# A change to a kernel

A Trainium2 kernel in raw Bass. Each change is traced through the code before it is run; then its result is given, and at the end why.

## The inputs

From the reference program:

~~~python
D_MODEL = 1024
BATCH = 1
SEQ = 256
DEPTH = 1
DA_HEADS = 8
DA_HEAD_DIM = 64
DA_V_DIM = 2 * DA_HEAD_DIM
DA_QK_W = DA_HEADS * 2 * DA_HEAD_DIM
DA_V_W = DA_HEADS * DA_V_DIM
Q_BLOCK = 128
DIL_PAIRS = ((128, 1), (512, 4), (2048, 16))
DIL_HEADS_PER_GROUP = 4
DIL_HEADS = DIL_HEADS_PER_GROUP * len(DIL_PAIRS)
DIL_HEAD_DIM = 64
DIL_W = DIL_HEADS * DIL_HEAD_DIM
DIL_OUT_W = DIL_HEADS_PER_GROUP * DIL_HEAD_DIM
N_BRANCH = 2
IN_COLS = 2 * DA_QK_W + DA_V_W + 3 * DIL_W + N_BRANCH * D_MODEL
ROPE_THETA = 500000.0
ROT_DIM = 16
D_FF = 2816
EPS = 1e-6
NEG = -1e30
N_META = 16
D_HY = 512
HY_GROUPS = 8
HY_SHORT = 3
HY_EMB = 33
HY_BANDS = (HY_EMB - 1) // 2
HY_FFN = 64
HY_TARGET = 1e-2
HY_DECAY_HI = 0.3
HY_DECAY_LO = 1.5
D_RG = 1024
RG_HEADS = 8
RG_HEAD_DIM = D_RG // RG_HEADS
RG_CONV = 4
RG_C = 8.0
PEER_HEADS = 8
N_KEYS = 128
N_EXPERTS = N_KEYS * N_KEYS
D_KEY = 256
D_HALF = D_KEY // 2
PEER_TOPK = 16
PEER_CHUNK = 16
D_IN = 3 * D_HY + 2 * D_RG + 2 * D_MODEL
def setup_inputs(seed=0):
    out = dict(first_inputs(seed))
    for name, value in second_inputs(seed + 1).items():
        if name != "x":
            out[name + "_2"] = value
    return out
def setup_inputs(seed=0):
    import zlib
    import numpy as np
    out = dict(_drawn_inputs(seed))
    spreads = {}
    factors = {'g_final_2': 8.287,
     'g_mix_2': 2.815,
     'b_gate_2': 7.675,
     'hy_conv_b_2': 2.895,
     'hy_b1_2': 2.889,
     'hy_freq_2': 8.0,
     'rg_gate_b_2': 27.47,
     'g_ffn_2': 30.728,
     'rg_conv_b_2': 6.03}
    for name, (base, spread) in spreads.items():
        noise = np.random.default_rng([zlib.crc32(name.encode()), seed]).standard_normal(out[name].shape)
        drawn = base * np.exp(spread * noise) if base else spread * noise
        out[name] = __import__('jax').numpy.asarray(drawn.astype(out[name].dtype))
    for name, factor in factors.items():
        out[name] = (out[name] * factor).astype(out[name].dtype)
    return out
~~~

## The kernel

This version passes the check below. Parts that the changes do not touch are left out, as marked.

~~~python
import math
from contextlib import ExitStack
import numpy as np
import concourse.bass as bass
from concourse import mybir
F32 = mybir.dt.float32
F32R = mybir.dt.float32r
I32 = mybir.dt.int32
U32 = mybir.dt.uint32
ALU = mybir.AluOpType
ACT = mybir.ActivationFunctionType
AX = mybir.AxisListType
P = 128
D = 1024
KT = D // P
T = 256
NM = 16
L = T + NM
# ... lines 19 to 33 left out
RT = D // P
RG_C = 8.0
PH = 8
NK = 128
NA = 42
# ... lines 39 to 44 stand in the diff
STAGES = [
    ("ffn1", 3 * FT), ("qk", 28), ("va", KT), ("vd", KT), ("gates", 16), ("proj_b", 2), ("proj_a", 8),
    ("out1", 8), ("ffn2", 3 * FT), ("rgx", 8), ("hyena", 12), ("rggate", 4), ("rgg", 8), ("gl", 16),
    ("hyout", 4), ("rgout", 8), ("out2", 8), ("wq", 16), ("experts", 2 * NK),
]
START, N_CHUNKS = {}, 0
for _name, _n in STAGES:
    START[_name] = N_CHUNKS
    N_CHUNKS += _n
def _split_plan():
    by, hi, lo, before, slot = [], [], [], [], []
# ... lines 56 to 96 left out
NORMS = ["g_pre_ffn1", "g_post_ffn1", "g_pre_mix", "g_post_mix", "g_pre_ffn2", "g_post_ffn2", "g_mix_2",
# ... lines 98 to 104 left out
def build(nc, x_d, meta_d, pos_d, stream_d, cols_d, w1_d, w2_d, w3_d, zt_d, decay_d, dft_d, idft_d, mask_d, sq_d, keys_d, out_d):
    with ExitStack() as ctx:
        place = {}
        def sb(name, shape, dt=F32):
            place[name] = -(-nc.sbuf_base // 32) * 32
            return ctx.enter_context(nc.sbuf_tensor(name, shape, dt))
        def over(name, under, at, shape):
            return nc.alloc_sbuf_tensor_at(name, shape, dtype=F32R, offset=place[under] + 4 * at)
        def sem(name):
            return ctx.enter_context(nc.semaphore(name))
        ring = sb("ring", [P, NS, CW])
        x = sb("x", [P, KT, L])
        h = sb("h", [P, KT, L])
        sq = sb("sq", [P, KT, L])
        cols = sb("cols", [P, N_COLS])
# ... lines 120 to 126 stand in the diff
        arena = sb("arena", [P, NK * T])
        aux = sb("aux", [P, 6240])
        HI_AT, MORE_AT = NK * T - NW * CW, 14592
        main_hi = over("main_hi", "arena", HI_AT, [P, NW, CW])
        more_hi = over("more_hi", "arena", MORE_AT, [P, NW, CW])
        low_hi = over("low_hi", "arena", 0, [P, 2, CW])
        ring_lo = over("ring_lo", "ring", 0, [P, NS, CW])
        h_parts = over("h_hi", "sq", 0, [P, KT, L]), over("h_lo", "h", 0, [P, KT, L])
        VALUES_AT, MAPS_AT = 9472, 19712
        oa_parts = over("oa_parts", "arena", VALUES_AT, [P, 2, DA_H, T])
# ... lines 137 to 142 stand in the diff
        class Space:
            def __init__(self, base, at=0):
# ... lines 145 to 155 left out
        def col(name, n=0):
            at = COL[name] + n
            return cols[:, at:at + 1]
# ... lines 159 to 181 left out
        rope_c, rope_s = s.take(T), s.take(T)
# ... lines 183 to 185 left out
        first = s.at
        raw, rot = s.take(2, T), s.take(2, T)
        qk = s.take(28, T)
        va, vd = s.take(2, D), s.take(2, 3 * DIL_H * DH)
        sg = s.take(16, T)
# ... lines 191 to 221 left out
        pq = s.take(16, T)
# ... lines 223 to 239 left out
        chunk_done = sem("chunk_done")
        hi_ready = sem("hi_ready")
        lo_pool, lo_dve = sem("lo_pool"), sem("lo_dve")
        h_hi, h_lo = sem("h_hi"), sem("h_lo")
# ... lines 244 to 249 left out
        dve_step = sem("dve_step")
        act_step = sem("act_step")
# ... lines 252 to 257 stand in the diff
        loaded_part = [sem(f"loaded_part{n}") for n in range(KT // 2)]
        flt_pe, flt_arg, flt_sin, flt_k = sem("flt_pe"), sem("flt_arg"), sem("flt_sin"), sem("flt_k")
        lam_prod, lam_sum, lam_exp = sem("lam_prod"), sem("lam_sum"), sem("lam_exp")
# ... lines 261 to 263 left out
        raw_copied, swapped, qk_ready = sem("raw_copied"), sem("swapped"), sem("qk_ready")
        v_copied, gate_copied = sem("v_copied"), sem("gate_copied")
# ... lines 266 to 280 left out
        pq_copied, sc_out, sc_copied = sem("pq_copied"), sem("sc_out"), sem("sc_copied")
# ... lines 282 to 287 left out
        def acc(n):
            return ps[:, n // 2, (n % 2) * T:(n % 2 + 1) * T]
        def token_tiles(w):
            return ((P, slice(0, 2)), (NM, slice(2, 3)))[:1 if w == T else 2]
        def rstd(w):
            return ps[:, 7, 0:w]
        def gate_bank(n):
            return ps[:, 4 + n % 2 if n < DA_H else 7 if n == 14 else 6, 0:T]
        def real(buf, k):
            return buf[:, k, NM:L]
# ... lines 298 to 301 left out
        def hi_part(c):
            if c >= START["experts"]:
                return peer_hi[:, SLOT[c], :]
            if SLOT[c] >= 2 * NW:
# ... lines 306 to 312 stand in the diff
            return ps[:, (4, 5, 0, 1, 2, 3)[n % 6], :]
# ... lines 314 to 320 stand in the diff
            return i * step + n if step else n
        def expert_u(e):
# ... lines 323 to 329 left out
        def _(sp):
# ... lines 331 to 347 left out
        def _(pool):
# ... lines 349 to 394 left out
        def _(act_e):
            steps = [0]
            def link(ins):
                steps[0] += 1
                ins.then_inc(act_step, 1)
                act_e.wait_ge(act_step, steps[0])
# ... lines 401 to 406 left out
            def root(n, w, half=False):
                act_e.wait_ge(ssq_ready, n + 1)
                for p, c in token_tiles(w):
                    ins = A(root_t[0:p, c], ps[0:p, 6, c], ACT.Sqrt, scale=(4.0 if half else 1.0) / D, bias=(eps_half if half else eps_full)[0:p, :])
                ins.then_inc(std_ready, 1)
# ... lines 412 to 436 left out
            def hi_to(c):
                for n in range(todo[0], c + 1):
                    if BY[n]:
                        hi(n)
                todo[0] = c + 1
# ... lines 442 to 466 left out
            def ffn(f, base):
# ... lines 468 to 481 left out
                if f == 0:
                    act_e.wait_ge(rope_arg, 2)
                    A(rope_s, ang, ACT.Sin).then_inc(rope_sin, 1)
                    A(rope_c, angq, ACT.Sin).then_inc(rope_sin, 1)
# ... lines 486 to 496 left out
            act_e.dma_start(mask, mask_d).then_inc(loaded_mask, 16)
            sqrt_table()
# ... lines 499 to 515 stand in the diff
                act_e.wait_ge(chunk_done, START["qk"] + n + 1)
                if n >= 2:
                    act_e.wait_ge(swapped, n - 1)
                A(raw[:, n % 2, :], qk_bank(n)[:, 0:T], ACT.Copy).then_inc(raw_copied, 1)
                hi_to(START["qk"] + n + 5)
# ... lines 521 to 523 left out
            act_e.wait_ge(r_kept, 2)
            for b in range(4):
                A(va[:, b // 2, (b % 2) * 512:(b % 2 + 1) * 512], ps[:, b, :], ACT.Copy, scale=rstd_t[:, b // 2:b // 2 + 1]).then_inc(v_copied, 1)
            hi_to(START["gates"] + 2)
            def da_exps(hd):
# ... lines 529 to 531 left out
                for c in range(2):
                    for q in range(2):
                        A(da_p[:, hd % 2, 2 * c + q, :], ps[:, 2 * (hd % 2) + c, q * T:(q + 1) * T], ACT.Exp,
                          bias=small[:, 64 + 8 * (hd % 2) + 2 * c + q:65 + 8 * (hd % 2) + 2 * c + q], scale=DH ** -0.5,
                          accum_out=small[:, 80 + 8 * (hd % 2) + 2 * c + q:81 + 8 * (hd % 2) + 2 * c + q]).then_inc(da_exp, 1)
# ... lines 537 to 570 left out
            act_e.wait_ge(gate_copied, 13)
            A(sg[:, 0:13, :], sg[:, 0:13, :], ACT.Sigmoid).then_inc(sg_ready, 1)
            for hd in range(DA_H):
                act_e.wait_ge(oa_ready, hd + 1)
                A(oa_parts[:, 0, hd, :], oa[:, hd, :], ACT.Copy).then_inc(oa_hi, 1)
            act_e.wait_ge(gate_copied, 2 * KT)
            A(sg[:, 13:16, :], sg[:, 13:16, :], ACT.Sigmoid).then_inc(sg_ready, 1)
            for n in range(KT):
                hi_to(START["proj_a"] + n + 3)
                act_e.wait_ge(merged_ready, n + 1)
                A(merged_parts[:, 0, n, :], mix_bank(n), ACT.Copy).then_inc(merged_hi, 1)
# ... lines 582 to 590 left out
            for k in range(KT):
                act_e.wait_ge(x_ready, KT + k + 1)
                scaled_hi(4, k, "g_pre_ffn2")
            root(4, T)
            ffn(1, START["ffn2"])
            sqrt_table()
# ... lines 597 to 613 stand in the diff
            for n in range(12):
                part = (2, 1, 0)[n // 4] * HYT + n % 4
                act_e.wait_ge(chunk_done, START["hyena"] + n + 1)
                A(hu[:, n, :], in2_bank(RT + n)[:, 0:L], ACT.Identity, scale=col("hy_conv_w_2", 12 + part), bias=col("hy_conv_b_2", part)).then_inc(hy_tap, 1)
                hi_to(min(START["hyena"] + n + 5, START["rggate"] - 1))
            for d in range(2):
                for g in range(2):
                    for t in range(RT):
# ... lines 622 to 627 left out
                        A(r_g[d][:, t, :] if g == 0 else gate, gate, ACT.Sigmoid, bias=col("rg_gate_b_2", n)).then_inc(rg_sig, 1)
                    if d == 0 and g == 0:
                        for n in range(3):
                            act_e.wait_ge(vt_turned, n + 1)
                            A(vt(n)[0:LT[n][1], :], ps[0:LT[n][1], n, :], ACT.Copy).then_inc(vt_ready, 1)
                    hi_to(START["rgg"] + 1 + 2 * d + g)
            def rgg_copy(n):
                act_e.wait_ge(chunk_done, START["rgg"] + n + 1)
                A(gg[:, n, :], side_bank(n)[:, 0:T], ACT.Copy).then_inc(rgg_copied, 1)
                hi_to(START["rgg"] + n + 4)
            act_e.wait_ge(sp_ready, 2)
            for d in range(2):
                act_e.wait_ge(rg_sig, (2 * d + 1) * RT)
                for t in range(RT):
                    A(m_g[d][:, t, :], r_g[d][:, t, :], ACT.Tanh, scale=small[:, 160 + 8 * d + t:161 + 8 * d + t]).then_inc(rg_tanh, 1)
# ... lines 643 to 659 left out
            for n in range(16):
# ... lines 661 to 663 left out
                A(sgl[:, n, :], side_bank(n)[:, 0:T], ACT.Sigmoid, bias=col("b_gate_2", n)).then_inc(gl_sig, 1)
                if n < 12:
                    hi_to(START["gl"] + n + 4)
                elif n == 12:
                    act_e.wait_ge(rg_ready, 1)
                    A(gg_parts[:, 0, :, :], gg[:, :, :], ACT.Copy).then_inc(gg_hi, 1)
            hi_to(START["rgout"] + 3)
            for n in range(KT):
                hi_to(START["rgout"] + n + 3)
                act_e.wait_ge(merged2_ready, n + 1)
                A(merged2_parts[:, 0, n, :], side_bank(n)[:, 0:T], ACT.Copy).then_inc(merged2_hi, 1)
            for k in range(KT):
                hi_to(START["out2"] + k + 3)
                if k == KT - 1:
# ... lines 678 to 695 stand in the diff
            scores_out(3)
            base = START["experts"]
# ... lines 698 to 707 left out
            A(ew[:, 2, :, :], ew[:, 2, :, :], ACT.Exp).then_inc(ce_ready, 1)
# ... lines 709 to 717 left out
            def gates_out(q, i=0, step=0):
                act_e.wait_ge(g_token, i * step + (q + 1) if step else q + 1)
                t = bass.ds(i * (4 * step) + 4 * q, 4) if step else slice(4 * q, 4 * q + 4)
                A(gates_all[:, NA:NK, t], ps[:, 4 + q % 4, :].rearrange("p (t e) -> p e t", t=4)[:, NA:NK, :], ACT.Copy).then_inc(g_copied, 1)
# ... lines 722 to 751 left out
            for k in range(KT):
                act_e.wait_ge(x_ready, 4 * KT + k + 1)
# ... lines 754 to 756 left out
        def _(dve):
            steps = [0]
            V = nc.vector
            def link(ins):
                steps[0] += 1
                ins.then_inc(dve_step, 1)
                dve.wait_ge(dve_step, steps[0])
            def inverse_root(n, w):
                dve.wait_ge(std_ready, n + 1)
                for p, c in token_tiles(w):
                    ins = V.reciprocal(rstd_t[0:p, c], root_t[0:p, c])
                ins.then_inc(rstd_ready, 1)
# ... lines 769 to 790 stand in the diff
            def reduce_angle(a, q):
                link(V.tensor_scalar(q, a, 1.0 / TWO_PI, ROUND, ALU.mult, ALU.add))
                link(V.tensor_scalar(q, q, -ROUND, None, ALU.add))
                link(V.scalar_tensor_tensor(a, q, -PI1, a, ALU.mult, ALU.add))
                link(V.scalar_tensor_tensor(a, q, -PI2, a, ALU.mult, ALU.add))
                link(V.scalar_tensor_tensor(a, q, -PI3, a, ALU.mult, ALU.add))
                return V.tensor_scalar(a, a, PI_IN, -PI_IN, ALU.min, ALU.max)
            def input_lo(use, w=T):
                for k in range(KT):
                    dve.wait_ge(h_hi, use * KT + k + 1)
                    V.tensor_tensor(h_parts[1][:, k, L - w:L], h[:, k, L - w:L], h_parts[0][:, k, L - w:L].bitcast(F32), ALU.subtract).then_inc(h_lo, 1)
            def lo(c, i=0, his=0, los=0):
                dve.wait_ge(hi_ready, later(HI[c], i, his))
                V.tensor_tensor(ring_lo[:, c % NS, :], ring[:, c % NS, :], hi_part(c).bitcast(F32), ALU.subtract).then_inc(lo_dve, 1)
# ... lines 805 to 813 left out
            def rope_angles():
# ... lines 815 to 820 left out
                V.tensor_scalar(ang, ang, col("rope_sign"), None, ALU.mult).then_inc(rope_arg, 2)
            for n in (1, 2):
                V.tensor_tensor(small[:, n - 1:n], col(f"lambda_q{n}"), col(f"lambda_k{n}"), ALU.mult).then_inc(lam_prod, 1)
            lam = cols[:, COL["rg_lambda_2"]:COL["rg_lambda_2"] + 16]
            V.scalar_tensor_tensor(small[:, 32:48], lam, -1.0, lam, ALU.mult, ALU.max).then_inc(lam_e, 1)
            def filter_angle(layer):
                dve.wait_ge(flt_pe, layer + 1)
                b, at = COL[("hy_b1_2", "hy_b2_2")[layer]], COL["hy_freq_2"] + layer
                link(V.tensor_scalar(arg[0:FW, :], ps[0:FW, 7, 0:L], cols[0:FW, b:b + 1], cols[0:FW, at:at + 1], ALU.add, ALU.mult))
                reduce_angle(arg[0:FW, :], turn[0:FW, :]).then_inc(flt_arg, 1)
            def ffn(f, base):
                def one(n, done, buf):
# ... lines 833 to 839 stand in the diff
                    V.tensor_copy(ffn_act[0][:, buf, :], up).then_inc(act_hi, 1)
                    dve.wait_ge(act_hi, n)
                    V.tensor_tensor(ffn_act[1][:, buf, :], up, ffn_act[0][:, buf, :].bitcast(F32), ALU.subtract).then_inc(act_ready, 1)
# ... lines 843 to 860 left out
            residual(1)
            for k in range(KT):
# ... lines 863 to 870 stand in the diff
                    tn = LT[m][1]
                    dve.wait_ge(loaded_const, 16 * N_CONST)
# ... lines 873 to 876 left out
                    V.tensor_tensor(ksum[0:tn, m, :], kfb[0:tn, 0, :], back, ALU.add).then_inc(flt_k, 1)
                    V.tensor_tensor(kdif[0:tn, m, :], kfb[0:tn, 0, :], back, ALU.subtract).then_inc(flt_k, 1)
# ... lines 879 to 885 left out
                if n == 25:
                    dve.wait_ge(lam_exp, 2)
# ... lines 888 to 901 left out
                    V.tensor_scalar(small[:, 160:176], pl, RG_C, None, ALU.mult).then_inc(sp_ready, 1)
                    V.tensor_scalar(small[:, 176:192], pl, -RG_C, None, ALU.mult).then_inc(sp_ready, 1)
            for n in range(28):
# ... lines 905 to 908 left out
                V.tensor_tensor(qk[:, n, :], rot[:, n % 2, :], straight, ALU.add).then_inc(qk_ready, 1)
                dve.wait_ge(qk_ready, n + 1)
                between(n)
            dve.wait_ge(chunk_done, START["gates"])
            for b in range(4):
                c0, cn = (b % 2) * 512, (512, 256)[b % 2]
# ... lines 915 to 921 stand in the diff
                link(V.tensor_reduce(small[:, 48 + o:52 + o], ps[:, 2 * (hd % 2):2 * (hd % 2) + 2, :].rearrange("p c (q k) -> p c q k", q=2), AX.X, ALU.max, negate=True))
                V.tensor_scalar(small[:, 64 + o:68 + o], small[:, 48 + o:52 + o], DH ** -0.5, None, ALU.mult).then_inc(da_nbias, 1)
            def da_mix(hd):
                dve.wait_ge(da_exp, 4 * (hd + 1))
                o = 80 + 8 * (hd % 2)
                link(V.reciprocal(small[:, o:o + 4], small[:, o:o + 4]))
# ... lines 928 to 930 left out
                for q in range(2):
                    link(V.tensor_scalar(da_t[:, q, :], da_p[:, hd % 2, 2 + q, :], small[:, o + 2 + q:o + 3 + q], None, ALU.mult))
                    V.scalar_tensor_tensor(da_a[:, hd % 2, q, :], da_p[:, hd % 2, q, :], small[:, o + q:o + q + 1], da_t[:, q, :], ALU.mult, ALU.add).then_inc(da_mixed, 1)
# ... lines 934 to 982 left out
            V.tensor_scalar(sub_root_t, ps[:, 0, 0:2 * DA_H], f / P, f * EPS, ALU.mult, ALU.add).then_inc(sub_var, 1)
# ... lines 984 to 986 left out
            for hd in range(DA_H):
                dve.wait_ge(sub_spread, hd // 2 + 1)
                V.scalar_tensor_tensor(oa[:, hd, :], ot[:, hd, :], col("g_subln"), acc(hd), ALU.mult, ALU.mult).then_inc(oa_ready, 1)
# ... lines 990 to 996 left out
            def merged_low(n):
                dve.wait_ge(merged_hi, n + 1)
                V.tensor_tensor(merged_parts[:, 1, n, :], mix_bank(n), merged_parts[:, 0, n, :].bitcast(F32), ALU.subtract).then_inc(merged_lo, 1)
            for n in range(KT):
                link(V.tensor_tensor(merged[:, n, :], acc(n), sg[:, 8 + n, :], ALU.mult))
            for n in range(KT):
                dve.wait_ge(chunk_done, START["proj_a"] + n + 1)
                link(V.tensor_tensor(mix_bank(n), mix_bank(n), sg[:, n, :], ALU.mult))
                V.tensor_tensor(mix_bank(n), merged[:, n, :], mix_bank(n), ALU.add).then_inc(merged_ready, 1)
# ... lines 1006 to 1009 left out
            for k in range(KT):
                scaled_lo(2, k, "g_pre_ffn2")
# ... lines 1012 to 1020 stand in the diff
                    if j > 1:
                        dve.wait_ge(dve_step, steps[0] - 1)
                    V.scalar_tensor_tensor(xc[0][:, n, j:L], src[:, 0:L - j], col("rg_conv_w_2", j * RT + n), xc[0][:, n, j:L], ALU.mult, ALU.add).then_inc(dve_step, 1)
                    if j > 1:
                        dve.wait_ge(dve_step, steps[0])
                    ins = V.scalar_tensor_tensor(xc[1][:, n, 0:T - j], src[:, NM + j:L], col("rg_conv_w_2", (4 + j) * RT + n), xc[1][:, n, 0:T - j], ALU.mult, ALU.add)
                    steps[0] += 1
                    if j < 3:
                        ins.then_inc(dve_step, 1)
                        steps[0] += 1
                dve.wait_ge(dve_step, steps[0])
                ins.then_inc(rg_conv, 1)
            for n in range(12):
                dve.wait_ge(hy_tap, n + 1)
                src = in2_bank(RT + n)
                part = (2, 1, 0)[n // 4] * HYT + n % 4
                link(V.scalar_tensor_tensor(hu[:, n, 1:L], src[:, 0:L - 1], col("hy_conv_w_2", part), hu[:, n, 1:L], ALU.mult, ALU.add))
                V.scalar_tensor_tensor(hu[:, n, 0:L - 1], src[:, 1:L], col("hy_conv_w_2", 24 + part), hu[:, n, 0:L - 1], ALU.mult, ALU.add).then_inc(hy_conv, 1)
# ... lines 1039 to 1119 left out
            V.tensor_tensor(gg_parts[:, 1, :, :], gg[:, :, :], gg_parts[:, 0, :, :].bitcast(F32), ALU.subtract).then_inc(gg_lo, 1)
# ... lines 1121 to 1125 left out
            def merged2_low(n):
                dve.wait_ge(merged2_hi, n + 1)
                V.tensor_tensor(merged2_parts[:, 1, n, :], side_bank(n)[:, 0:T], merged2_parts[:, 0, n, :].bitcast(F32), ALU.subtract).then_inc(merged2_lo, 1)
            for n in range(KT):
# ... lines 1130 to 1132 left out
                V.tensor_tensor(mix, sgl[:, n, :], mix, ALU.add).then_inc(merged2_ready, 1)
# ... lines 1134 to 1137 left out
            for n in range(KT):
                if n + 3 < KT:
# ... lines 1140 to 1148 stand in the diff
                link(V.max(vals[:, 0:8], src))
                V.max_index(idx[:, 0:8], vals[:, 0:8], src)
                link(V.match_replace(scratch, vals[:, 0:8], src, -3.0e38))
# ... lines 1152 to 1158 left out
            for t in range(2):
# ... lines 1160 to 1166 left out
                V.tensor_tensor(ew[:, 2, t, :].rearrange("p (h k) -> p h k", k=TOPK), cv[:, t, :, :],
                                cv[:, t, :, 0:1].to_broadcast([P, PH, TOPK]), ALU.subtract).then_inc(cv_ready, 1)
# ... lines 1169 to 1261 left out
        def _(pe):
            M = nc.tensor.matmul
# ... lines 1264 to 1277 left out
            def tile(c, out, parts, ready=None):
                low(c)
                for k in range(KT):
                    if ready:
                        pe.wait_ge(ready[0], ready[1] + k + 1)
                    ins = product(out, c, k * P, parts(k), k == 0, k == KT - 1)
                return ins
            def h_real(k):
                return h_parts[0][:, k, NM:L], h_parts[1][:, k, NM:L]
            def h_all(k):
# ... lines 1288 to 1290 left out
            def sum_of(n, k, w=T):
                if n and k == 0:
                    pe.wait_ge(std_ready, n)
                pe.wait_ge(sq_ready, KT * n + k + 1)
                for t, (t0, tn) in enumerate(LT[0:2] if w == T else LT):
                    ins = M(ps[0:tn, 6, t:t + 1], squares_at(n)[:, k, t0:t0 + tn], ones[:, 0:1], start=(k == 0 and t == 0), stop=(k == KT - 1), skip_group_check=True)
                if k == KT - 1:
                    ins.then_inc(ssq_ready, 1)
            def spread_rstd(n, w=T):
                pe.wait_ge(rstd_ready, n + 1)
# ... lines 1301 to 1319 stand in the diff
                        for m in (pair, pair + 1):
                            ins = M(outs[m], hi_part(first + m)[:, k * P:(k + 1) * P], parts(k)[1], start=False, stop=(k == KT - 1), skip_group_check=True)
# ... lines 1322 to 1328 stand in the diff
            pe.wait_ge(loaded_vec, 16 * 2)
            def ffn(f, base):
                def half(j, buf, part, i=0, step=0):
                    c = ffn_up(base, j) - 1 + part
                    low(c, i, step)
                    for k in range(KT):
                        if j == 0 and part == 0:
                            pe.wait_ge(h_lo, k + 1)
                        ins = product(ps[:, 4 + buf, part * T:(part + 1) * T], c, k * P, h_real(k), k == 0, k == KT - 1)
                    ins.then_inc(chunk_done, 1)
                def first(j, buf, i=0, step=0):
# ... lines 1340 to 1360 left out
                if f == 0:
                    half(0, 0, 0)
                    half(0, 0, 1)
                    for k in range(KT):
                        sum_of(0, k)
                    half(1, 1, 0)
# ... lines 1367 to 1373 stand in the diff
                plain = 2
                if f == 0:
                    turn(2)
                    pe.wait_ge(loaded_const, 16 * N_CONST)
                    pe.wait_ge(r_kept, 1)
                    M(ps[0:FW, 7, 0:L], w1[0:2 * HB + 1, :], zt[0:2 * HB + 1, :], start=True, stop=True).then_inc(flt_pe, 1)
# ... lines 1380 to 1382 left out
                    M(ps[0:FW, 7, 0:L], w2[0:FW, :], hdn[0:FW, :], start=True, stop=True).then_inc(flt_pe, 1)
# ... lines 1384 to 1387 left out
                        turn(m, i, 2)
                pe.wait_ge(act_ready, f * FT + FT)
# ... lines 1390 to 1395 stand in the diff
                    pe.wait_ge(qk_ready, n - 1)
                if n == 0:
                    pe.wait_ge(r_kept, 2)
                M(ps[:, 6 + n % 2, 0:T], swap, raw[:, n % 2, :], start=True, stop=True).then_inc(swapped, 1)
            def between(n):
                if n == 8:
                    pe.wait_ge(iota_ready, 1)
                    pe.wait_ge(qk_ready, 6)
# ... lines 1404 to 1413 left out
                if n in (17, 20, 23):
                    m = (n - 17) // 3
                    f0, fn = LT[m]
                    pe.wait_ge(flt_k, 6 + 2 * m)
                    for d, src in ((0, ksum), (1, kdif)):
# ... lines 1419 to 1434 stand in the diff
                    between(m + 1)
                    turned = m + 1
            swap_tile(27)
            pe.wait_ge(flt_k, 12)
            pe.wait_ge(qk_ready, 26)
            for name, width, b0 in (("va", D, 0), ("vd", 3 * DIL_H * DH, 4)):
                if b0:
                    pe.wait_ge(qk_ready, 28)
# ... lines 1443 to 1544 left out
            for n in range(KT):
                if n >= 4:
                    pe.wait_ge(merged_lo, n - 3)
                elif n == 2:
                    pe.wait_ge(gate_copied, 16)
# ... lines 1550 to 1554 left out
            for n in range(2, KT):
                tile(START["out1"] + n, acc(n), merged_of).then_inc(chunk_done, 1)
                if n % 2 and n > 1:
                    sum_of(3, n - 3)
                    sum_of(3, n - 2)
# ... lines 1560 to 1576 stand in the diff
                else:
                    pe.wait_ge(hy_conv, n - 5)
                tile(START["hyena"] + n, in2_bank(RT + n)[:, 0:L], h_all).then_inc(chunk_done, 1)
            for d in range(2):
                w = L if d == 0 else T
                for g in range(2):
                    c = START["rggate"] + 2 * d + g
                    land(c)
                    for t in range(RT):
# ... lines 1586 to 1592 left out
                        M(side_bank(n)[:, 0:w], ring[:, c % NS, t * P:(t + 1) * P], xc[d][:, t, :], start=True, stop=True).then_inc(rg_gated if t < RT - 1 else chunk_done, 1)
# ... lines 1594 to 1617 left out
            for n in range(RT):
# ... lines 1619 to 1622 left out
                tile(START["rgg"] + n, side_bank(n)[:, 0:T], h_real).then_inc(chunk_done, 1)
                if n in (1, 3, 5):
                    spectrum(n // 2)
            for m in range(16):
# ... lines 1627 to 1630 left out
                tile(START["gl"] + m, side_bank(m)[:, 0:T], h_real).then_inc(chunk_done, 1)
# ... lines 1632 to 1647 left out
            opening(START["out2"], [ps[:, 0, 0:T], ps[:, 1, 0:T]], (True, True), merged2_of, merged2_hi, merged2_lo, 0)
            for n in range(2, KT):
# ... lines 1650 to 1662 stand in the diff
                    pe.wait_ge(sc_copied, 2 * (g - 1))
                for t in range(2):
# ... lines 1665 to 1675 stand in the diff
            key_scores(15)
            base = START["experts"]
            def first(e, i=0, step=0):
# ... lines 1679 to 1742 left out
def _stream(i):
# ... lines 1744 to 1760 left out
    parts = (
# ... lines 1762 to 1797 left out
def _constants():
# ... lines 1799 to 1814 left out
    for dil, half in DIL:
        seen = ((q - k) % dil == 0) & (abs(q - k) <= half * dil)
# ... lines 1817 to 1847 left out
~~~

## The check

Each version is built for the chip and then run in the instruction-level simulator with its race detector on. The run must end, and the outputs must be finite and agree with the reference within bounds. A version can fail by a data race, a semaphore race, a deadlock, NaN or inf, wrong values, a read of memory that it has not written, or a refusal by the build. The simulator fills memory that was never written with NaN and refuses most reads of bytes that still belong to an earlier tile. The race detector takes semaphore waits and drains, with what follows from them, as order. Queue order serves between TensorE's matmuls and transposes, except in the row-tile case below; on another engine it does not order a compute instruction's write after an earlier compute instruction's read, whatever the distance. It also counts as data races, when nothing orders them, two engines on one PSUM bank and 32-partition quadrant, reads included; two matmuls from different row tiles of one tiling mode into one bank and quadrant; and two Pool instructions in which different Q7 cores both read or both write the same 16 partitions, the cores being counted from each operand's start partition. A wait on an engine's compute instruction covers its earlier compute instructions. Most reads of SBUF or PSUM bytes last written under another tensor's name are refused, padding included.

## Change 1, to the kernel above

~~~diff
--- before.py
+++ after.py
@@ -39,6 +39,7 @@
 TOPK = 16
 NS = 6
 NW = 3
+EARLY = 4
 CW = 1024
 SIX = ("ffn1", "qk", "va", "vd", "ffn2", "rgx", "hyena", "wq")
 FIVE = ("rgg", "gl", "rgout", "out2")
@@ -120,7 +121,7 @@
         square = sb("square", [P, 3, P])
         ident, swap, ones = square[:, 0, :], square[:, 1, :], square[:, 2, :]
         stat = sb("stat", [P, 2, 32])
-        rstd_out = sb("rstd_out", [P, T])
+        rstd_out = sb("rstd_out", [P, L])
         root_t, rstd_t = stat[:, 0, 0:3], stat[:, 1, 0:3]
         sub_root_t, sub_rstd_t = stat[:, 0, 16:32], stat[:, 1, 16:32]
         small = sb("small", [P, 256])
@@ -137,6 +138,8 @@
         ffn_part = over("ffn_part", "arena", VALUES_AT + 2 * DA_H * T, [P, 2, 2, T])
         merged_parts = over("merged_parts", "arena", MAPS_AT, [P, 2, KT, T])
         merged2_parts = over("merged2_parts", "arena", RT * (2 * L + T), [P, 2, KT, T])
+        early_rgx = over("early_rgx_hi", "arena", 6400, [P, KT, L]), over("early_rgx_lo", "arena", 6400 + KT * L, [P, KT, L])
+        early_wq = over("early_wq_hi", "arena", 17664, [P, KT, T]), over("early_wq_lo", "arena", 17664 + KT * T, [P, KT, T])
         gg_parts = over("gg_parts", "arena", RT * (3 * L + 2 * T), [P, 2, RT, T])
         peer_split = over("peer_split", "aux", 0, [P, NW * CW + 4 * T])
         ps = ctx.enter_context(nc.psum_tensor("ps", [P, 8, 512], F32))
@@ -252,6 +255,7 @@
         sq_ready, ssq_ready, std_ready = sem("sq_ready"), sem("ssq_ready"), sem("std_ready")
         rstd_ready, rstd_spread = sem("rstd_ready"), sem("rstd_spread")
         sub_rstd, sub_spread = sem("sub_rstd"), sem("sub_spread")
+        early_hi, early_lo, early_scaled = sem("early_hi"), sem("early_lo"), sem("early_scaled")
         h_ready, x_ready = sem("h_ready"), sem("x_ready")
         y_done, gy_ready, r_kept, scaled, eps_set = sem("y_done"), sem("gy_ready"), sem("r_kept"), sem("scaled"), sem("eps_set")
         warm_set = sem("warm_set")
@@ -306,7 +310,7 @@
                 return low_hi[:, SLOT[c] - 2 * NW, :]
             return main_hi[:, SLOT[c], :] if SLOT[c] < NW else more_hi[:, SLOT[c] - NW, :]
         def qk_bank(n):
-            return ps[:, n - 3 if n in (4, 5) else (3, 0, 4, 5)[n % 4], :]
+            return ps[:, (4, 5, 0, 1, 2, 3)[n] if n < 6 else (4, 5, 0, 3)[(n - 6) % 4], :]
         def mix_bank(n):
             return ps[:, 4 + n % 4, 0:T]
         def in2_bank(n):
@@ -314,7 +318,7 @@
         def side_bank(n):
             return ps[:, (6, 7, 4, 5)[n % 4], :]
         def wq_bank(n):
-            return ps[:, (1, 3)[n] if n < 2 else 4 + n % 2, :]
+            return ps[:, (4, 5, 1, 3)[n] if n < 4 else 4 + n % 2, :]
         def squares_at(n):
             return squared if n in (0, 2, 4) else sq
         def later(n, i, step):
@@ -499,17 +503,16 @@
             hi_to(START["qk"] + 2)
             down_squares(1, 0, START["ffn1"])
             gained(1, "g_post_ffn1", True)
+            hi_to(START["qk"] + 4)
             for k in range(KT):
                 act_e.wait_ge(x_ready, k + 1)
                 scaled_hi(2, k, "g_pre_mix")
-                if k == 3:
-                    hi_to(START["qk"] + 4)
+            root(2, T)
             hi_to(START["qk"] + 5)
-            root(2, T)
             def between(n):
                 if n == 0:
                     act_e.wait_ge(lam_sum, 1)
-                    A(small[:, 4:6], ps[:, 2, 0:2], ACT.Exp).then_inc(lam_exp, 1)
+                    A(small[:, 4:6], ps[:, 3, 0:2], ACT.Exp).then_inc(lam_exp, 1)
                     act_e.wait_ge(lam_e, 1)
                     A(small[:, 16:32], small[:, 32:48], ACT.Exp, scale=-1.0).then_inc(lam_exp, 1)
             for n in range(28):
@@ -597,17 +600,20 @@
             hi_to(START["rgx"] + 2)
             down_squares(5, 1, START["ffn2"])
             gained(5, "g_post_ffn2", True)
+            hi_to(START["rgx"] + 4)
             act_e.wait_ge(loaded_const, 16 * N_CONST)
             for k in range(KT):
                 act_e.wait_ge(x_ready, 2 * KT + k + 1)
+                A(early_rgx[0][:, k, :], x[:, k, :], ACT.Copy, scale=col(NORMS[6], k)).then_inc(early_hi, 1)
                 squared_in(6, k, x[:, k, :], L)
-                if k == 3:
-                    hi_to(START["rgx"] + 4)
             root(6, L)
+            hi_to(START["rgx"] + 5)
             input_hi(0, L)
-            hi_to(START["rgx"] + 5)
             for n in range(RT):
-                act_e.wait_ge(chunk_done, START["rgx"] + n + 1)
+                if n < EARLY:
+                    act_e.wait_ge(early_scaled, n + 1)
+                else:
+                    act_e.wait_ge(chunk_done, START["rgx"] + n + 1)
                 for d in range(2):
                     A(xc[d][:, n, :], in2_bank(n)[:, 0 if d == 0 else NM:L], ACT.Identity, scale=col("rg_conv_w_2", 4 * d * RT + n), bias=col("rg_conv_b_2", d * RT + n)).then_inc(rg_tap, 1)
                 hi_to(START["rgx"] + n + 5)
@@ -678,18 +684,20 @@
                     hi_to(START["wq"] + 3)
                     sqrt_table()
                 act_e.wait_ge(x_ready, 3 * KT + k + 1)
+                A(early_wq[0][:, k, :], real(x, k), ACT.Copy, scale=col(NORMS[7], k)).then_inc(early_hi, 1)
                 squared_in(7, k, real(x, k))
             act_e.dma_start(keys, keys_d).then_inc(loaded_keys, 16)
+            hi_to(START["wq"] + 4)
             root(7, T)
             input_hi(KT)
-            hi_to(START["wq"] + 4)
             def scores_out(g):
                 for t in range(2):
                     act_e.wait_ge(sc_out, 2 * g + t + 1)
                     A(sc[:, t, 4 * g:4 * g + 4, :].rearrange("p a b -> p (a b)"), ps[:, 2 * t + g % 2, :], ACT.Copy).then_inc(sc_copied, 1)
             for n in range(16):
-                act_e.wait_ge(chunk_done, START["wq"] + n + 1)
-                A(pq[:, n, :], wq_bank(n)[:, 0:T], ACT.Copy).then_inc(pq_copied, 1)
+                if n >= EARLY:
+                    act_e.wait_ge(chunk_done, START["wq"] + n + 1)
+                    A(pq[:, n, :], wq_bank(n)[:, 0:T], ACT.Copy).then_inc(pq_copied, 1)
                 if n and n % 4 == 0:
                     scores_out(n // 4 - 1)
                 hi_to(START["wq"] + min(n + 5, 16 + NW - 1))
@@ -769,22 +777,27 @@
                 dve.wait_ge(rstd_spread, n + 1)
             def keep_rstd(n):
                 inverse_root(n, T)
-                V.tensor_copy(rstd_out[:], rstd(T)).then_inc(r_kept, 1)
+                V.tensor_copy(rstd_out[:, 0:T], rstd(T)).then_inc(r_kept, 1)
                 dve.wait_ge(r_kept, n // 2 + 1)
             def norm_in(n, name, src, dst, w):
                 inverse_root(n, w)
+                if n < 8:
+                    V.tensor_copy(rstd_out[:, 0:w], rstd(w))
                 for k in range(KT):
                     V.scalar_tensor_tensor(dst(k), src(k), col(name, k), rstd(w), ALU.mult, ALU.mult).then_inc(h_ready, 1)
             def residual(n):
                 inverse_root(n, T)
                 for k in range(KT + 1):
                     if k < KT:
-                        dve.wait_ge(gy_ready, n // 2 * KT + k + 1)
-                        V.tensor_tensor(h[:, k, 0:T], h[:, k, 0:T], rstd(T), ALU.mult).then_inc(dve_step, 1)
+                        dve.wait_ge(gy_ready, n // 2 * KT + (k | 1) + 1)
+                        V.tensor_tensor(acc(k), h[:, k, 0:T], rstd(T), ALU.mult).then_inc(dve_step, 1)
                         steps[0] += 1
                     if k:
                         dve.wait_ge(dve_step, steps[0] - (k < KT))
-                        V.tensor_tensor(real(x, k - 1), real(x, k - 1), h[:, k - 1, 0:T], ALU.add).then_inc(x_ready, 1)
+                        V.tensor_tensor(real(x, k - 1), real(x, k - 1), acc(k - 1), ALU.add).then_inc(x_ready, 1)
+            def early_low(seen, k, parts, src, name):
+                dve.wait_ge(early_hi, seen + k + 1)
+                V.scalar_tensor_tensor(parts[1][:, k, :], src, col(name, k), parts[0][:, k, :].bitcast(F32), ALU.mult, ALU.subtract).then_inc(early_lo, 1)
             def scaled_lo(use, k, name):
                 dve.wait_ge(h_hi, use * KT + k + 1)
                 V.scalar_tensor_tensor(h_parts[1][:, k, NM:L], real(x, k), col(name, k), h_parts[0][:, k, NM:L].bitcast(F32), ALU.mult, ALU.subtract).then_inc(h_lo, 1)
@@ -833,7 +846,7 @@
                     dve.wait_ge(chunk_done, done)
                     both = ps[:, 4 + buf, :].rearrange("p (a t) -> p a t", a=2)
                     up = ps[:, 4 + buf, T:2 * T]
-                    V.tensor_tensor(both, both, rstd_out[:].unsqueeze(1).to_broadcast([P, 2, T]), ALU.mult).then_inc(scaled, 1)
+                    V.tensor_tensor(both, both, rstd_out[:, 0:T].unsqueeze(1).to_broadcast([P, 2, T]), ALU.mult).then_inc(scaled, 1)
                     dve.wait_ge(silu_ready, n)
                     V.tensor_tensor(up, silu[:, buf, :], up, ALU.mult).then_inc(act_gated, 1)
                     dve.wait_ge(act_gated, n)
@@ -863,8 +876,8 @@
                 scaled_lo(1, k, "g_pre_mix")
             keep_rstd(2)
             dve.wait_ge(rope_sin, 2)
-            link(V.tensor_tensor(rope_s, rope_s, rstd_out[:], ALU.mult))
-            link(V.tensor_tensor(rope_c, rope_c, rstd_out[:], ALU.mult))
+            link(V.tensor_tensor(rope_s, rope_s, rstd_out[:, 0:T], ALU.mult))
+            link(V.tensor_tensor(rope_c, rope_c, rstd_out[:, 0:T], ALU.mult))
             def between(n):
                 if n in (7, 10, 13):
                     m = (n - 7) // 3
@@ -915,7 +928,7 @@
                 V.tensor_scalar(vd[:, b // 2, c0:c0 + cn], ps[:, 4 + b, 0:cn], rstd_t[:, b // 2:b // 2 + 1], None, ALU.mult).then_inc(v_copied, 1)
             def gate_scale(n):
                 dve.wait_ge(chunk_done, START["gates"] + n + 1)
-                V.tensor_tensor(sg[:, n, :], gate_bank(n), rstd_out[:], ALU.mult).then_inc(gate_copied, 1)
+                V.tensor_tensor(sg[:, n, :], gate_bank(n), rstd_out[:, 0:T], ALU.mult).then_inc(gate_copied, 1)
             def da_max(hd):
                 dve.wait_ge(da_scores, hd + 1)
                 o = 8 * (hd % 2)
@@ -1012,9 +1025,18 @@
             keep_rstd(4)
             ffn(1, START["ffn2"])
             residual(5)
+            for k in range(KT):
+                early_low(0, k, early_rgx, x[:, k, :], NORMS[6])
             norm_in(6, NORMS[6], lambda k: x[:, k, :], lambda k: h[:, k, :], L)
+            def scale_early(n):
+                dve.wait_ge(chunk_done, START["rgx"] + n + 1)
+                V.tensor_tensor(in2_bank(n)[:, 0:L], in2_bank(n)[:, 0:L], rstd_out[:, :], ALU.mult).then_inc(early_scaled, 1)
             input_lo(3, L)
+            scale_early(0)
+            scale_early(1)
             for n in range(RT):
+                if n + 2 < EARLY:
+                    scale_early(n + 2)
                 dve.wait_ge(rg_tap, 2 * n + 2)
                 src = in2_bank(n)
                 for j in range(1, 4):
@@ -1140,9 +1162,16 @@
                     lo(START["out2"] + n + 3)
                 dve.wait_ge(chunk_done, START["out2"] + n + 1)
                 V.tensor_tensor(real(x, n), real(x, n), ps[:, n % 4, 0:T], ALU.add).then_inc(x_ready, 1)
+                if n:
+                    early_low(KT, n - 1, early_wq, real(x, n - 1), NORMS[7])
             dve.wait_ge(x_ready, 32)
+            early_low(KT, KT - 1, early_wq, real(x, KT - 1), NORMS[7])
             norm_in(7, NORMS[7], lambda k: real(x, k), lambda k: real(h, k), T)
-            input_lo(4)
+            for n in range(EARLY):
+                if n == 2:
+                    input_lo(4)
+                dve.wait_ge(chunk_done, START["wq"] + n + 1)
+                V.tensor_tensor(pq[:, n, :], wq_bank(n)[:, 0:T], rstd_out[:, 0:T], ALU.mult).then_inc(early_scaled, 1)
             tiu = ti.bitcast(U32)
             ciu = ci.bitcast(U32)
             def top16(vals, idx, src, scratch):
@@ -1301,19 +1330,27 @@
                 for t, (t0, tn) in enumerate(LT[0:2] if w == T else LT):
                     ins = spread(ps[:, 7, t0:t0 + tn], rstd_t[0:tn, t:t + 1], tn)
                 ins.then_inc(rstd_spread, 1)
-            def opening(first, outs, begins, parts, hi_sem, lo_sem, seen, n=None):
-                for k in range(KT):
-                    pe.wait_ge(hi_sem, seen + k + 1)
+            def warm_up(n):
+                for _ in range(n):
+                    M(ps[:, 6, T:T + P], ident, ident, start=True, stop=True)
+            def opening(first, outs, begins, parts, hi_sem, lo_sem, seen, n=None, late=(0, 0, 0, 0), w=T, x_seen=None):
+                for step in range(KT + max(late)):
+                    if step < KT:
+                        pe.wait_ge(hi_sem, seen + step + 1)
                     for m, out in enumerate(outs):
-                        c = first + m
+                        c, k = first + m, step - late[m]
+                        if not 0 <= k < KT:
+                            continue
                         if k == 0:
                             low(c)
+                        if k == 0 and m == 3 and x_seen:
+                            pe.wait_ge(x_ready, x_seen)
                         M(out, hi_part(c)[:, k * P:(k + 1) * P], parts(k)[0], start=(k == 0 and begins[m]), stop=False, skip_group_check=True)
                         M(out, ring_lo[:, c % NS, k * P:(k + 1) * P], parts(k)[0], start=False, stop=False, skip_group_check=True)
-                    if n is not None and k:
-                        sum_of(n, k - 1)
-                if n is not None:
-                    sum_of(n, KT - 1)
+                    if n is not None and 1 <= step <= KT:
+                        sum_of(n, step - 1, w)
+                if n is not None and not max(late):
+                    sum_of(n, KT - 1, w)
                 for pair in range(0, len(outs), 2):
                     for k in range(KT):
                         pe.wait_ge(lo_sem, seen + k + 1)
@@ -1322,7 +1359,7 @@
                             if k == KT - 1:
                                 ins.then_inc(chunk_done, 1)
                     if n is not None and pair == 0:
-                        spread_rstd(n)
+                        spread_rstd(n, w)
             pe.wait_ge(warm_set, 1)
             for _ in range(12):
                 M(ps[:, 7, 0:T], warm[:, 0:P], warm, start=True, stop=True)
@@ -1367,7 +1404,6 @@
                     spread_rstd(0)
                     half(1, 1, 1)
                 else:
-                    pe.wait_ge(gy_ready, 2 * KT)
                     opening(base, [ps[:, 4 + m // 2, m % 2 * T:(m % 2 + 1) * T] for m in range(4)], (True, False, True, False), h_real, h_hi, h_lo, 2 * KT, 4)
                 pe.wait_ge(act_ready, f * FT + 1)
                 second(0, 0, True, False)
@@ -1390,6 +1426,7 @@
                 second(FT - 1, (FT - 1) % 2, False, True)
             ffn(0, START["ffn1"])
             spread_rstd(1)
+            warm_up(6)
             def swap_tile(n):
                 pe.wait_ge(raw_copied, n + 1)
                 if n >= 2:
@@ -1419,16 +1456,15 @@
                         for k, (t0, tn) in enumerate(LT):
                             ins = M(ps[0:fn, 1 + d, :], dft[0:tn, k, d, f0:f0 + fn], src[0:tn, k, :], start=(k == 0), stop=(k == 2))
                     ins.then_inc(flt_pe, 1)
-            pe.wait_ge(gy_ready, KT)
-            opening(START["qk"], [qk_bank(m)[:, 0:T] for m in range(4)], (True,) * 4, h_real, h_hi, h_lo, KT, 2)
+            opening(START["qk"], [qk_bank(m)[:, 0:T] for m in range(4)], (True,) * 4, h_real, h_hi, h_lo, KT, 2, (0, 0, 2, 4))
             pe.wait_ge(lam_prod, 2)
-            M(ps[:, 2, 0:2], ones, small[:, 0:2], start=True, stop=True).then_inc(lam_sum, 1)
+            M(ps[:, 3, 0:2], ones, small[:, 0:2], start=True, stop=True).then_inc(lam_sum, 1)
             turned = 0
             for n in range(4, 28):
                 if n == 5:
                     pe.wait_ge(lam_exp, 1)
                 elif n > 5:
-                    pe.wait_ge(qk_ready, n - 3 if n in (6, 7) or n > 9 else n - 7)
+                    pe.wait_ge(qk_ready, n - 5 if n < 9 else n - 3)
                 tile(START["qk"] + n, qk_bank(n)[:, 0:T], h_real).then_inc(chunk_done, 1)
                 for m in range(turned, min(turned + 2, n)):
                     swap_tile(m)
@@ -1560,17 +1596,16 @@
             for k in range(KT - 2, KT):
                 sum_of(3, k)
             spread_rstd(3)
+            warm_up(6)
             ffn(1, START["ffn2"])
             spread_rstd(5)
-            for k in range(KT):
-                sum_of(6, k, L)
-            pe.wait_ge(x_ready, 3 * KT)
-            spread_rstd(6, L)
-            opening(START["rgx"], [in2_bank(m)[:, 0:L] for m in range(4)], (True,) * 4, h_all, h_hi, h_lo, 3 * KT)
+            warm_up(6)
+            opening(START["rgx"], [in2_bank(m)[:, 0:L] for m in range(4)], (True,) * 4, lambda k: (early_rgx[0][:, k, :], early_rgx[1][:, k, :]),
+                    early_hi, early_lo, 0, 6, (0, 0, 2, 4), L)
             for n in range(4, RT):
                 if n >= 6:
                     pe.wait_ge(rg_conv, n - 5)
-                tile(START["rgx"] + n, in2_bank(n)[:, 0:L], h_all).then_inc(chunk_done, 1)
+                tile(START["rgx"] + n, in2_bank(n)[:, 0:L], h_all, (h_lo, 3 * KT) if n == EARLY else None).then_inc(chunk_done, 1)
             for n in range(12):
                 if n < 6:
                     pe.wait_ge(rg_conv, n + 3)
@@ -1650,13 +1685,12 @@
                 if n >= 4:
                     pe.wait_ge(x_ready, 24 + n - 3)
                 tile(START["out2"] + n, ps[:, n % 4, 0:T], merged2_of).then_inc(chunk_done, 1)
-            for k in range(KT):
-                sum_of(7, k)
-            pe.wait_ge(x_ready, 32)
-            spread_rstd(7)
             def key_scores(n):
                 g = n // 4
-                pe.wait_ge(pq_copied, n + 1)
+                if n < EARLY:
+                    pe.wait_ge(early_scaled, EARLY + n + 1)
+                else:
+                    pe.wait_ge(pq_copied, n - EARLY + 1)
                 if n == 0:
                     pe.wait_ge(loaded_keys, 16)
                 if n % 4 == 0 and g >= 2:
@@ -1665,11 +1699,16 @@
                     ins = M(ps[:, 2 * t + g % 2, (n % 4) * P:(n % 4 + 1) * P], pq[:, n, t * P:(t + 1) * P], keys[:, n, :], start=True, stop=True)
                     if n % 4 == 3:
                         ins.then_inc(sc_out, 1)
-            opening(START["wq"], [wq_bank(m)[:, 0:T] for m in range(4)], (True,) * 4, h_real, h_hi, h_lo, 4 * KT)
+            pe.wait_ge(x_ready, 3 * KT + 6)
+            opening(START["wq"], [wq_bank(m)[:, 0:T] for m in range(4)], (True,) * 4, lambda k: (early_wq[0][:, k, :], early_wq[1][:, k, :]),
+                    early_hi, early_lo, KT, 7, (0, 0, 0, 3), T, 4 * KT)
             turned = 0
             for n in range(4, 16):
-                pe.wait_ge(pq_copied, n - 1)
-                tile(START["wq"] + n, wq_bank(n)[:, 0:T], h_real).then_inc(chunk_done, 1)
+                if n < EARLY + 2:
+                    pe.wait_ge(early_scaled, n + 1)
+                else:
+                    pe.wait_ge(pq_copied, n - EARLY - 1)
+                tile(START["wq"] + n, wq_bank(n)[:, 0:T], h_real, (h_lo, 4 * KT) if n == EARLY else None).then_inc(chunk_done, 1)
                 for m in range(turned, min(turned + 2, n)):
                     key_scores(m)
                     turned = m + 1
~~~

### Trace

1. Hunks in order.
- `EARLY = 4`. `rstd_out` grows from T to L columns (64 bytes per partition).
- Four F32R tensors over `arena`: rgx pair at words 6400–8576–10752, wq pair at 17664–19712–21760.
- Semaphores `early_hi`, `early_lo`, `early_scaled`.
- `qk_bank` becomes 4,5,0,1,2,3 and then cycles 4,5,0,3; `wq_bank` starts 4,5,1,3.
- ACT: moved `hi_to`/`root`, lambda Exp from bank 3, `early_rgx`/`early_wq` copies, pq copies only for n >= 4.
- DVE: `norm_in` also fills `rstd_out`; `residual` goes through `acc(k)`; `early_low`, `scale_early`, pq scaling for n < 4.
- PE: `warm_up` in bank 6, staggered `opening`, `gy_ready`/`x_ready` waits removed or moved, new pq waits.

2. Does `residual` collide with ACT on a bank? `acc(0)` and `acc(1)` share bank 0. For k=0 the wait is `gy_ready >= base + (0|1) + 1 = base+2`, so both halves have been produced by `gained`. k=2 gives base+4, k=7 gives base+8. The base for n=5 is `5 // 2 * KT = 16`, after residuals 1 and 3. The add takes one PSUM and one SBUF input, which is legal, and `dve_step` orders each product before its add. ACT has left each bank before DVE writes it.

3. Can PE enter banks 0 and 1 early, now that `pe.wait_ge(gy_ready, KT)` is gone? In the qk opening, m=2 (bank 0) starts at step 2 after `h_hi >= KT+3`. ACT reached that after `x_ready >= 3`, so adds 0–2 are done and bank 0 is finished. m=3 (bank 1) starts at step 4, after add 4; bank 1 ended with add 3. Chunks 4 and 5 (banks 2, 3) and the lambda matmul follow all eight `h_hi`. The late list closes this.

4. qk bank reuse. n=6 takes bank 4 from n=0 and waits `qk_ready` 1; n=7 waits 2; n=8 takes bank 0 from n=2 and waits 3. n=9 takes bank 3 from n=5 and waits 6. n=10 waits 7 for n=6; n=27 waits 24 for n=23. n=5 waits `lam_exp` 1 before overwriting bank 3. Filter products use banks 1 and 2, whose last qk users are n=3 and 4, while `between(8)` waits `qk_ready` 6. va writes banks 0–3 after `qk_ready` 26; n=24 and 25 are the last users of banks 0 and 3. All agree.

5. ffn(1) lost its `gy_ready` wait. Its opening consumes h_hi up to 3*KT, hence every x add of the preceding residual, before `second` touches banks 0–3. Bank 7 is rewritten only after `rstd_ready`, from a DVE instruction later than the residual reads.

6. `warm_up` writes bank 6 columns 256–383. Each call follows `spread_rstd`, which waits `rstd_ready`, which follows ACT's read of bank 6. The next `sum_of` opens with `start=True`. No accumulation group is split by it.

7. rgx opening: banks 4, 5, 0, 1. early_hi 3 means x_ready 2*KT+3; early_hi 5 means 2*KT+5: same clearance as step 3. `early_low` waits `early_hi`, which also orders x's last add. sum_of runs at steps 1–8 of the twelve, so k=7 is covered at step 8. `root(6, L)` comes after the ACT loop, so there is no cycle; chunks through rgx+4 were split beforehand. `scale_early` multiplies L columns by `rstd_out[:, :]`, all written by the w=L copy. Its write-to-read order passes through h_ready, ACT's h_hi and `input_lo(3, L)`. ACT waits `early_scaled` 1–4; tile 6 takes bank 4 after `rg_conv` 1. This part is ordered and algebraically equal.

8. wq opening. Bank 1's last out2 user is n=5, closed by `x_ready >= 30`. Bank 3's is n=7, closed by `x_seen` 32 at step 3, m=3. At ACT's k=7, hi_to runs to wq+3 before its x wait. DVE's `early_low(KT, n-1, ...)` trails by one and needs only an x_ready already given, so no deadlock appears.

9. pq counts: n=4 and 5 wait `early_scaled` 5 and 6 and free banks 4 and 5. n=6 waits `pq_copied` 1, chunk 4's copy. key_scores 0–3 wait 5–8, and key_scores(4) waits 1. Scores g=1 enter banks 1 and 3 after key_scores(3) saw 8, so DVE has left them. tile(4) waits h_lo 4*KT+k+1, supplied when DVE reaches n == 2; chunks wq+1 to wq+3 need no such thing.

10. Is `rstd_out` ordered before the n=0 pq read? `V.tensor_copy(rstd_out[:, 0:w], rstd(w))` increments nothing. Eight `scalar_tensor_tensor` instructions follow, then `wait_ge(chunk_done, wq+1)`. That increment comes in pair 0, before PE's `spread_rstd(7)`, so it says nothing about the copy. `input_lo(4)`, whose h_hi wait would cover it, comes only at n == 2. The reads for n=0 and 1 rest on nine and more queue places, not on a semaphore. The Trainium skill's VectorE page measures staleness only for consecutive operations and says one intervening DVE operation removes it. The check denies queue order at any distance to a write after a read; this is a read after a write, far apart. Values are safe by that measurement; a strict detector could still object.

11. Reverse hazards on `rstd_out`: copy 6 follows ffn reads linked by `scaled` and `silu_ready`. Copy 7 follows scale_early reads linked by `early_scaled` and `rg_tap`.

12. Arena. The rgx pair starts where `merged2_parts` starts and wq starts at more_hi's end, 14592+3072=17664. Owners of these words at those times, and pq's place, lie in left-out lines. Each early tensor is written under its own name before being read. The 64-byte growth is small, and N_COLS is unseen.

13. Weighing: banks, counts and deadlocks close. The riskiest access is the pq read of `rstd_out` for n=0 and 1, closed only by the eight intervening norm instructions. A data race there is the chief alternative; the unseen arena layout is second. The forecast is a pass, held moderately.

Verdict before the run: it passes the check (chance of passing: 57 in 100).

### Result

The version failed with a data race.

~~~text
RaceCondition: Single-core race (core 0)
READ(rstd_out) without proper synchronization with prior op WRITE(rstd_out) which is DVE instruction #906, but this READ is only synchronized with DVE instructions through #905.
Prior Instruction I-4182 : DVE TensorCopy wait:S[rstd_spread]>=8 out=[dt.float32@rstd_out_set:[[272, 128], [1, 256]]] in=[dt.float32@ps_set+3584:[[4096, 128], [1, 256]]] 
Current Instruction I-4192 : DVE TensorTensor wait:S[chunk_done]>=279 out=[dt.float32@arena_set:[[32768, 128], [1, 256]]] in=[dt.float32@ps_set+2048:[[4096, 128], [1, 256]], dt.float32@rstd_out_set:[[272, 128], [1, 256]]] op=AluOpType.mult  update:S[early_scaled]++1
~~~

## Trying a fix

Step 10 named this fault: write #906 (I-4182) is `norm_in`'s copy into `rstd_out`, and I-4192 is the n = 0 `pq` product, ordered only through #905. Distance gives no order. A semaphore wait on the copy at its source covers n = 0 and 1.

~~~diff
--- before.py
+++ after.py
@@ -783,5 +783,5 @@
                 inverse_root(n, w)
                 if n < 8:
-                    V.tensor_copy(rstd_out[:, 0:w], rstd(w))
+                    link(V.tensor_copy(rstd_out[:, 0:w], rstd(w)))
                 for k in range(KT):
                     V.scalar_tensor_tensor(dst(k), src(k), col(name, k), rstd(w), ALU.mult, ALU.mult).then_inc(h_ready, 1)
~~~

`link` increments `dve_step` on the copy and waits for that count, so every later Vector read of `rstd_out`, in the `pq` products and in `scale_early`, follows the write. The counter and `steps[0]` rise together, and the wait needs nothing from another engine, so no deadlock comes from it. The remaining risk is a second fault further on: the unseen arena place of `pq` against `early_wq`, or a left-out wait on `pq_copied`. Chance of passing: 77 in 100.

The patched version passed the check.

The run confirms that a completion wait on the copy ends this race and that no second fault followed; the patched version was not run on a chip. The patch cures the fault by adding real order. It also waits at n = 6, where the failed run reported no race: `scale_early(0)` comes there after `input_lo(3, L)`, which waits for `h_hi`. ScalarE's wait for the norm products on that path stands in left-out lines. By the same rule, an increment on the copy with its wait just before the `pq` loop should also serve, though that form was not run.

## Why change 1 failed

The deciding rule comes from the check: semaphore waits and drains, with what follows from them, count as order, and among compute instructions queue order serves only between TensorE's matmuls and transposes, except in the row-tile case. Before the change, `keep_rstd` was the printed writer of `rstd_out`, and it raised `r_kept` and waited for it. The first four `pq` tiles were ScalarE copies that did not read `rstd_out`.

A chip would probably not be harmed: eight Vector operations stand between copy and read at n = 0, though this pair was not run on a chip.

The trace in hindsight. Step 10 found the exact pair and did not count it as a fault. It set the finding aside because the check "denies queue order at any distance to a write after a read; this is a read after a write". That took the denied case for the only one. Among compute instructions the check grants queue order to TensorE alone, so a DVE read after a DVE write needs a wait or a drain at any distance. The measurement in the VectorE page speaks of silicon and not of the detector.

Step 13 then called the read "closed only by the eight intervening norm instructions", which close nothing for this check, and ranked the race as the chief alternative rather than the forecast. The patched version passed with the banks and semaphore counts of steps 2, 4, 8 and 9 unchanged.

To carry over. When an instruction on an engine other than TensorE writes what a later instruction on the same engine reads, find a wait or a drain between them that covers the write. The write need not carry the increment itself: a wait on a later compute instruction of that engine, direct or through another engine, covers it too. Operations in between may satisfy the chip as measured, but not this check.
